# A change to a kernel

A Trainium2 kernel in raw Bass. Each change is traced through the code before it is run; then its result is given, and at the end why.

## The inputs

From the reference program:

~~~python
D_MODEL = 1024
BATCH = 1
SEQ = 256
DEPTH = 2
DEC_BATCH = 1
DEC_SEQ = 256
PAST_LEN = 128
N_EVEN = (DEPTH + 1) // 2
N_ODD = DEPTH // 2
EPS = 1e-6
SSD_HEADS = 16
SSD_HEAD_DIM = 64
SSD_INNER = SSD_HEADS * SSD_HEAD_DIM
SSD_GROUPS = 2
SSD_HPG = SSD_HEADS // SSD_GROUPS
SSD_STATE = 128
SSD_CONV = 3
SSD_CHUNK = 128
SSD_CONV_DIM = SSD_INNER + 2 * SSD_GROUPS * SSD_STATE
MLA_HEADS = 8
MLA_Q_LORA = 256
MLA_KV_LORA = 128
MLA_NOPE = 128
MLA_ROPE = 64
MLA_V = 128
MLA_QBLOCK = 128
ROPE_THETA = 10000.0
EVEN_IN = SSD_INNER + SSD_CONV_DIM + 2 * SSD_HEADS + MLA_Q_LORA + MLA_KV_LORA + MLA_ROPE
EVEN_MIX = SSD_INNER + MLA_HEADS * MLA_V
GLA_HEADS = 4
GLA_KEY = D_MODEL // 2
GLA_VAL = D_MODEL
GLA_HK = GLA_KEY // GLA_HEADS
GLA_HV = GLA_VAL // GLA_HEADS
GLA_GATE_RANK = 16
GLA_GATE_NORM = 16.0
GLA_CHUNK = 64
ODD_IN = 2 * GLA_KEY + 2 * GLA_VAL + 2 * GLA_GATE_RANK
D_FF = 2816
FFN_CONV = 3
kernel_name = 'hybrid_ssd_mla_gla_encoder'
~~~

The reference program's inputs, by name, type and shape:

~~~text
x_prompt: float32 [1, 256, 1024]
x_sample: float32 [1, 256, 1024]
hyb_w_in: float32 [1, 1024, 3040]
ssd_conv_w: float32 [1, 3, 1536]
ssd_conv_b: float32 [1, 1536]
ssd_a_log: float32 [1, 2, 16]
ssd_dt_bias: float32 [1, 2, 16]
ssd_d: float32 [1, 16]
ssd_norm_w: float32 [1, 1024]
mla_q_norm_w: float32 [1, 256]
mla_w_qb: float32 [1, 256, 1536]
mla_kv_norm_w: float32 [1, 128]
mla_w_kvb: float32 [1, 128, 2048]
hyb_w_out: float32 [1, 2048, 1024]
gla_w_in: float32 [1, 1024, 3104]
gla_w_gk2: float32 [1, 2, 16, 512]
gla_b_gk: float32 [1, 2, 512]
gla_norm_w: float32 [1, 256]
gla_w_out: float32 [1, 1024, 1024]
ffn_w_in: float32 [2, 1024, 5632]
ffn_conv_w: float32 [2, 3, 5632]
ffn_conv_b: float32 [2, 5632]
ffn_w_out: float32 [2, 2816, 1024]
norm_w: float32 [2, 4, 1024]
~~~

## The kernel

This version passes the check below. Parts that the changes do not touch are left out, as marked.

~~~python
from contextlib import ExitStack
import concourse.bass as bass
import numpy as np
from concourse import mybir
F32, F32R = mybir.dt.float32, mybir.dt.float32r
ACT, ALU, AX = mybir.ActivationFunctionType, mybir.AluOpType, mybir.AxisListType
P = 128
D = 1024
KD = D // P
SEQ, NREQ = 256, 2
T = SEQ * NREQ
NBLK = T // P
EPS = 1e-6
HEADS, HDIM = 16, 64
GHEADS = 8
QLORA, NOPE, ROPE, MHEADS = 256, 128, 64, 8
QSCALE = float(NOPE + ROPE) ** -0.5
GLA_HEADS, CH = 4, 64
# ... lines 19 to 21 left out
FF = 2816 // P
# ... lines 23 to 25 left out
BASE, BLOCKS, _at = {}, [], 0
for _n, _c, _k in STREAM:
    BASE[_n] = _at
# ... lines 29 to 32 left out
WIDE = [(BASE["hout"] + 4, BASE["gin"] + 9), (BASE["gout"] + 3, TOTAL)]
def _slots():
    had, seen = {s: s - 2 * SLOTS for s in range(SLOTS)}, [0] * MORE_SLOTS
    slot, after, loads, split_at = [], [], [], {}
# ... lines 37 to 52 left out
LATE = {0: (7,), 1: (7,), 2: (6, 7), 3: (7,)}
# ... lines 54 to 56 left out
PAIRS = KD // 2
# ... lines 58 to 61 left out
for _n, _c in [("norm", 64), ("cw", 36), ("cb", 12), ("dtb", 1), ("alog", 1), ("dskip", 8), ("ssdn", 8), ("qn", 2),
# ... lines 63 to 68 left out
def build_program(nc, x_in, w_stream, w_gk, params, consts, rope, glac, out):
    ctx = ExitStack()
    with ctx:
        sems = {}
        def sem(name):
            if name not in sems:
                sems[name] = ctx.enter_context(nc.semaphore(name))
            return sems[name]
        def sb(name, cols, dtype=F32, stack=ctx, parts=P):
            return stack.enter_context(nc.sbuf_tensor(name, [parts, cols], dtype))
        xres = sb("xres", KD * T)
        raw, wlo, whi = [], [], []
        def slot(i, stack):
            with ExitStack() as s:
# ... lines 83 to 90 left out
        with ExitStack() as s:
            xtok_late = sb("xtok1", NBLK * T, F32, s)
        with ExitStack() as s:
            vp1 = sb("vp1", NBLK * 2 * P, F32, s)
            prob1 = sb("prob1", 4 * SEQ, F32, s)
        with ExitStack() as s:
            kk1 = sb("kk1", NREQ * NCH * SEQ, F32, s)
        cbuf = [sb(f"cbuf{i}", T) for i in range(4)]
        par = sb("par", NPARAM)
        ident = sb("ident", P)
        ones = sb("ones", SEQ)
        small = sb("small", 16)
        with ExitStack() as s:
            xw_hi = sb("xw_hi", KD * T, F32R, s)
            xw_lo = sb("xw_lo", KD * T, F32R, s)
# ... lines 106 to 114 stand in the diff
            gsq = [sb(f"gsq{i}", T, F32, s) for i in range(4)]
            kk3 = sb("kk3", NREQ * NCH * SEQ, F32, s)
            att = [sb(f"att{i}", NREQ * 2 * SEQ, F32, s) for i in range(2)]
        sb("xw_region", 2 * KD * T)
        with ExitStack() as s:
            zbuf = sb("zbuf", KD * T, F32, s)
            mq = sb("mq", 4 * T, F32, s)
            co_hi = sb("co_hi", MHEADS * T, F32R, s)
            co_lo = sb("co_lo", MHEADS * T, F32R, s)
            cosin = sb("cosin", 2 * T, F32, s)
            cst = sb("cst", NCONST - P, F32, s)
# ... lines 126 to 132 stand in the diff
                sqbuf = [sb(f"sqbuf{i}", T, F32, q) for i in range(2)]
            with ExitStack() as q:
                m_hyb = sb("m_hyb", KD * T, F32, q)
            with ExitStack() as q:
                qn_hi = sb("qn_hi", 2 * T, F32R, q)
# ... lines 138 to 144 left out
                vp0 = sb("vp0", NBLK * 2 * P, F32, q)
# ... lines 146 to 149 left out
        with ExitStack() as s:
            sb("zbuf_mq", 12 * T, F32, s)
            ebuf = [sb(f"ebuf{i}", 3 * T, F32, s) for i in range(2)] + [ebuf2, ebuf3]
            cbm = sb("cbm", 4 * 3 * SEQ, F32, s)
# ... lines 154 to 162 stand in the diff
            sb("to_kk0", 592, F32, s)
            for i in range(SLOTS, MORE_SLOTS):
                slot(i, s)
        with ExitStack() as s:
            sqx_ffn = sb("sqx_ffn", KD * T, F32, s)
        with ExitStack() as s:
            with ExitStack() as q:
# ... lines 170 to 173 left out
            with ExitStack() as q:
                vtok = sb("vtok", NBLK * D, F32, q)
                with ExitStack() as q2:
                    qt2 = sb("qt2", T, F32, q2)
                    ek2 = sb("ek2", T, F32, q2)
                    qt3 = sb("qt3", T, F32, q2)
                    sb("to_gl_slice_4", 2 * T, F32, q2)
                    ek3 = sb("ek3", T, F32, q2)
# ... lines 182 to 184 left out
                gsum = sb("gsum", 4 * NBLK, F32, q)
                with ExitStack() as q2:
                    qx = [sb(f"qx{i}", NREQ * P, F32, q2) for i in range(2)]
                    diag = sb("diag", 4 * P, F32, q2)
                wgk = sb("wgk", 2 * 4 * P, F32, q)
                wsel = sb("wsel", P, F32, q)
                with ExitStack() as q2:
                    qx += [sb(f"qx{i}", NREQ * P, F32, q2) for i in (2, 3)]
# ... lines 193 to 198 left out
            with ExitStack() as q:
                m_gla = sb("m_gla", KD * T, F32, q)
        bank = [ctx.enter_context(nc.psum_tensor(f"bank{i}", [P, T], F32)) for i in range(8)]
        def ck(t, c, n=1):
            return t[:, bass.ds(c * T, n * T)]
# ... lines 204 to 207 left out
        def prm(name, c=0):
            return par[:, bass.ds(PCOLS[name] + c, 1)]
# ... lines 210 to 219 left out
        PER_HALF |= {"res_t": NREQ * PAIRS, "res_x": NREQ * PAIRS}
        PER_NORM = {"res_hi": NREQ * KD, "res_lo": NREQ * KD, "res_sq": NREQ * PAIRS, "res_red": NREQ, "res_ss": 1,
# ... lines 222 to 229 left out
        w_hi, w_lo, mm = sem("w_hi"), sem("w_lo"), sem("mm_block")
# ... lines 231 to 233 left out
        def load(sp, f):
# ... lines 235 to 237 left out
            elif f in (WIDE[1][0], WIDE[1][0] + 1):
                sp.wait_ge(sem("gla_s"), 2 * GLA_HEADS)
            elif f >= SLOTS:
                sp.wait_ge(mm, AFTER[f] + 1)
# ... lines 242 to 247 left out
        def lo(eng, engine, f):
            s, n = SLOT[f], BLOCKS[f][3] * P
            eng.wait_ge(w_hi, f + 1)
            engine.tensor_tensor(wlo[s][:, 0:n], raw[s][:, 0:n], whi[s][:, 0:n].bitcast(F32),
                                 ALU.subtract).then_inc(w_lo, 1)
# ... lines 253 to 264 left out
        def product(pe, f, out_ap, a_hi, a_lo, kts=None, k0=0, w0=0, start=True, stop=True, by_chunk=None, r=None,
# ... lines 266 to 269 left out
            for k in range(kts):
# ... lines 271 to 277 left out
                if frees_last and k == 0:
                    first.then_inc(mm, 1)
                if beside and done + k + 1 in beside:
                    beside[done + k + 1]()
            if last_of_block:
                last.then_inc(mm, 1)
# ... lines 284 to 329 left out
        def pe_out_sums(pe, k, r):
            pe.wait_ge(sem("out_acc"), of("out_acc", k) + EARLY[k] - 1)
            pe.wait_ge(sem("out_lsq"), of("out_lsq", k) + len(LATE[k]) * (r + 1))
            for b in (2 * r, 2 * r + 1):
                parts = [sqacc] + [cbuf[2 + i] for i in range(len(LATE[k]))]
# ... lines 335 to 342 left out
        def pe_group(pe, k, name, banks):
            base = BASE[name]
            for r in range(NREQ):
                for c in range(KD):
                    pe.wait_ge(sem("res_lo"), of("res_lo", k) + r * KD + c + 1)
                    for j in range(GROUP[k]):
# ... lines 349 to 352 left out
                        if r == 1 and c == KD - 1:
                            last.then_inc(mm, 1)
# ... lines 355 to 367 left out
        def act_out(act, k, m_tile, between=None):
            name, per = OUT[k]
            base = BASE[name]
            for c in range(EARLY[k]):
# ... lines 372 to 374 left out
                act.wait_ge(mm, base + (c + 1) * per)
# ... lines 376 to 379 left out
                nc.scalar.activation(ck(m_tile, c), obank(k, c)[:], ACT.Copy,
                                     scale=prm("norm", m_norm(k) + c)).then_inc(sem("out_m"), 1)
            his(act, base + EARLY[k] * per)
            nc.scalar.activation(small[:, k + 1:k + 2], prm("eps"), ACT.Sqrt)
            def late(r):
                for i, c in enumerate(LATE[k]):
# ... lines 386 to 391 left out
                    nc.scalar.activation(ckr(m_tile, c, r)[:, 0], late_bank(k, c, r), ACT.Copy,
                                         scale=prm("norm", m_norm(k) + c)).then_inc(sem("out_m"), 1)
            def deviation(r):
                act.wait_ge(sem("out_ss"), of("out_ss", k) + r + 1)
                nc.scalar.activation(small[:, 8 + 2 * r:10 + 2 * r], bank[7][:, 2 * r:2 * r + 2], ACT.Sqrt,
                                     bias=prm("eps"), scale=1.0 / D).then_inc(sem("out_sd"), 1)
# ... lines 398 to 409 left out
        def act_res_high(act, k, r, c0, c1):
            for c in range(c0, c1):
                act.wait_ge(sem("res_x"), of("res_x", k) + r * PAIRS + c // 2 + 1)
                nc.scalar.activation(ckr(xw_hi, c, r)[:, 0], ckr(xres, c, r)[:, 0], ACT.Copy,
                                     scale=prm("norm", x_norm(k) + c)).then_inc(sem("res_hi"), 1)
# ... lines 415 to 418 left out
        def act_res_rstd(act, k, at):
            act.wait_ge(sem("res_ss"), of("res_ss", k) + 1)
            nc.scalar.activation(small[:, 12:16], bank[7][:, 4:8], ACT.Sqrt, bias=prm("eps"),
                                 scale=1.0 / D).then_inc(sem("res_sd"), 1)
# ... lines 423 to 459 left out
        def dve_res(dve, k, m_tile):
# ... lines 461 to 463 left out
            def scale(r, i):
# ... lines 465 to 471 left out
            def add(r, i):
# ... lines 473 to 489 left out
        def dve_res_low(dve, k, r, c):
            dve.wait_ge(sem("res_hi"), of("res_hi", k) + r * KD + c + 1)
            nc.vector.scalar_tensor_tensor(out=ckr(xw_lo, c, r)[:, 0], in0=ckr(xres, c, r)[:, 0],
                                           scalar=prm("norm", x_norm(k) + c), in1=ckr(xw_hi, c, r)[:, 0].bitcast(F32),
                                           op0=ALU.mult, op1=ALU.subtract).then_inc(sem("res_lo"), 1)
        def dve_res_rstd(dve, k, sqx):
            for r in range(NREQ):
                dve.wait_ge(sem("res_sq"), of("res_sq", k) + (r + 1) * PAIRS)
                nc.vector.tensor_reduce(of_request(sqacc, r),
                                        sqx[:].rearrange("p (c r s) -> p r s c", c=KD, r=NREQ)[:, r], AX.X,
                                        ALU.add).then_inc(sem("res_red"), 1)
# ... lines 501 to 503 left out
        def act_start(act):
            hi(act, 0)
            act.wait_ge(sem("par_in"), 16)
            for r in range(NREQ):
                for c in range(KD):
                    if c % 2 == 0:
                        act.wait_ge(sem(f"x_in{r * PAIRS + c // 2}"), 16)
                    nc.scalar.activation(ckr(xw_hi, c, r)[:, 0], ckr(xres, c, r)[:, 0], ACT.Copy,
                                         scale=prm("norm", x_norm(-1) + c)).then_inc(sem("res_hi"), 1)
# ... lines 513 to 531 left out
        def dve_taps(dve, src, dst, w, n, of, center, taps, count):
            dve.wait_ge(sem(center), count + 1)
            nc.vector.scalar_tensor_tensor(out=req(dst[:])[:, :, 1:SEQ], in0=req(src[:])[:, :, 0:SEQ - 1],
                                           scalar=prm(w, of), in1=req(dst[:])[:, :, 1:SEQ], op0=ALU.mult,
                                           op1=ALU.add).then_inc(sem(taps), 1)
            dve.wait_ge(sem(taps), 2 * count + 1)
            nc.vector.scalar_tensor_tensor(out=req(dst[:])[:, :, 0:SEQ - 1], in0=req(src[:])[:, :, 1:SEQ],
                                           scalar=prm(w, of + 2 * n), in1=req(dst[:])[:, :, 0:SEQ - 1], op0=ALU.mult,
                                           op1=ALU.add).then_inc(sem(taps), 1)
# ... lines 541 to 553 left out
        def act_fin(act, l):
            base = BASE[f"fin{l}"]
            for t in range(FF):
                for u in range(2):
# ... lines 558 to 560 left out
                    nc.scalar.activation(cbuf[u][:], ubuf[u][:], ACT.Identity, bias=prm(f"fb{l}", u * FF + t),
                                         scale=prm(f"fw{l}", 2 * FF + u * FF + t)).then_inc(sem("fin_mid"), 1)
# ... lines 563 to 567 left out
                nc.scalar.activation(cbuf[2][:], cbuf[0][:], ACT.Gelu_apprx_tanh).then_inc(sem("fin_gelu"), 1)
# ... lines 569 to 571 left out
                nc.scalar.activation(ck(g_hi, t), cbuf[3][:], ACT.Copy).then_inc(sem("fin_hi"), 1)
        def dve_fin(dve, l):
            base = BASE[f"fin{l}"]
            def low(t):
                dve.wait_ge(sem("fin_hi"), of("fin_hi", l) + t + 1)
                nc.vector.tensor_tensor(ck(g_lo, t), cbuf[3][:], ck(g_hi, t).bitcast(F32), ALU.subtract).then_inc(
                    sem("fin_lo"), 1)
            for t in range(FF):
                for u in range(2):
                    j = 2 * t + u
                    dve.wait_ge(mm, base + j + 1)
# ... lines 583 to 594 left out
                nc.vector.tensor_tensor(cbuf[3][:], cbuf[2][:], cbuf[1][:], ALU.mult).then_inc(
# ... lines 596 to 607 left out
        def pe_hin(pe):
            base = BASE["hin"]
            pe_start(pe, [hbank(j) for j in range(3)])
            def block(j):
                if j == 22:
                    pe.wait_ge(sem("cb_set"), 16)
# ... lines 614 to 636 left out
        def act_hin(act):
            base = BASE["hin"]
            def conv(t, ft):
                for u in range(2):
# ... lines 641 to 644 left out
                    nc.scalar.activation(cbuf[u][:], ubuf[u][:], ACT.Identity, bias=prm("cb", c),
                                         scale=prm("cw", 12 + c)).then_inc(sem("hin_mid"), 1)
                for u in range(2):
# ... lines 648 to 650 left out
                    nc.scalar.activation(ck(xbc, c), cbuf[u][:], ACT.Silu).then_inc(sem("hin_silu"), 1)
# ... lines 652 to 665 left out
            act.wait_ge(sem("dt_dve"), 9)
            act.dma_start(at_both[64:128, :].bitcast(F32), at_lo[:].bitcast(F32)).then_inc(sem("at_in"), 16)
            turns(act, SIDE, Z0, conv)
            for j in range(2 * Z0, 24):
                gate(j)
                i = j - TURN0
                if 0 <= i < NBLK:
                    act.wait_ge(sem("xs_T"), 2 * i + 1)
                    nc.scalar.activation(xtok[0][:, i * T:(i + 1) * T], bank[4][:],
                                         ACT.Copy).then_inc(sem("xtok_act"), 1)
# ... lines 676 to 678 left out
        def dve_hin(dve):
            base = BASE["hin"]
            for j in range(4):
                dve.wait_ge(mm, base + j + 1)
                scaled(dve, ck(mq, j), hbank(j)).then_inc(sem("hin_u"), 1)
# ... lines 684 to 686 left out
            def conv(t, ft):
                for u in range(2):
                    c = 2 * t + u - 4
                    dve.wait_ge(mm, base + 2 * t + u + 1)
# ... lines 691 to 693 left out
                for u in range(2):
                    c = 2 * t + u - 4
                    dve_taps(dve, ubuf[u], cbuf[u], "cw", 12, c, "hin_mid", "hin_taps", c)
# ... lines 697 to 701 left out
            for j in range(2 * Z0, 24):
                u = j % 2
                dve.wait_ge(mm, base + j + 1)
# ... lines 705 to 707 left out
                    dve.wait_ge(sem("hin_zsilu"), j - 17)
                scaled(dve, ubuf[u][:], hbank(j)).then_inc(sem("hin_u"), 1)
                if j < 2 * Z0 + 2:
                    dve_mla_rstd(dve, u)
# ... lines 712 to 721 stand in the diff
                    dve_mask(dve, 0)
                if j == 22:
                    dve_mask(dve, 1)
                    dve_least(dve, 2)
                    dve_mask(dve, 2)
# ... lines 727 to 743 stand in the diff
                                 bias=prm("dtb")[0:64]).then_inc(sem("dt_act"), 1)
            act.wait_ge(sem("dt_act"), 1)
            nc.scalar.activation(cbuf[2][0:64, :], cbuf[2][0:64, :], ACT.Exp, scale=-1.0).then_inc(sem("dt_act"), 1)
            nc.scalar.activation(small[0:64, 0:1], prm("alog")[0:64], ACT.Exp).then_inc(sem("dt_act"), 1)
# ... lines 748 to 756 stand in the diff
                ins.then_inc(sem("dt_dve"), 1)
            def done(k):
                dve.wait_ge(sem("dt_dve"), k)
            dve.wait_ge(sem("dt_act"), 4)
            done(1)
            step(nc.vector.tensor_tensor(dt_f, dt_f, cbuf[3][0:64, :], ALU.add))
            done(2)
            step(nc.vector.tensor_scalar(dta_f, dt_f, small[0:64, 0:1], -1.0, ALU.mult, ALU.mult))
            done(3)
            for r in range(NREQ):
                f = slice(r * SEQ, (r + 1) * SEQ)
                step(nc.vector.tensor_tensor_scan(out=a_f[0:32, f], data0=ones[0:32, 0:SEQ], data1=dta_f[0:32, f],
                                                  initial=0.0, op0=ALU.mult, op1=ALU.add))
                step(nc.vector.tensor_tensor_scan(out=a_f[32:64, f][:, ::-1], data0=ones[32:64, 0:SEQ],
                                                  data1=dta_f[32:64, f][:, ::-1],
                                                  initial=0.0, op0=ALU.mult, op1=ALU.add))
            done(7)
# ... lines 774 to 792 stand in the diff
        def pe_x_turn(pe, i):
            if i == 0:
                pe.wait_ge(sem("hin_silu"), 12)
            else:
                pe.wait_ge(sem("xtok_act"), i)
                pe.wait_ge(sem("xtok_dve"), i)
# ... lines 799 to 804 left out
            if i:
                pe.wait_ge(sem("cb_set"), 4 * i)
# ... lines 807 to 811 left out
                                        ck(xbc, 10 + g)[:, r * SEQ:(r + 1) * SEQ], start=True, stop=True)
            last.then_inc(sem("cb_mm"), 1)
        def dve_x_turn(dve, i):
            g, r = i // 2, i % 2
# ... lines 816 to 824 stand in the diff
                dve_mla_scale(dve)
# ... lines 826 to 847 stand in the diff
            def add_square(c):
                pool.wait_ge(sem("ssd_sq"), c + 1)
                if c % 4:
                    if c % 4 > 1:
# ... lines 852 to 894 stand in the diff
                                               in1=bank[4 + c % 2][:], op0=ALU.mult, op1=ALU.add).then_inc(
                                                   sem("ssd_y"), 1)
                dve.wait_ge(sem("ssd_y"), 2 * c + 1)
                nc.vector.tensor_tensor(ck(zbuf, c), ck(zbuf, c), ck(xbc, c), ALU.mult).then_inc(sem("ssd_y"), 1)
            for n in range(HEADS):
                if n + 3 < HEADS:
# ... lines 901 to 908 stand in the diff
        def dve_group_rstd(dve, g):
# ... lines 910 to 934 stand in the diff
                if c >= 3:
                    act.wait_ge(sem("ssd_acc"), group_adds(c - 2))
                nc.scalar.activation(group_rstd[c // 4][:] if c % 4 == 0 else sqbuf[c % 2][:], ck(zbuf, c),
# ... lines 938 to 946 stand in the diff
        def act_group_deviation(act):
            for g in range(2):
                act.wait_ge(sem("ssd_ss"), g + 1)
                nc.scalar.activation(group_rstd[g][:], bank[6 + g][:], ACT.Sqrt, bias=prm("eps"),
                                     scale=2.0 / D).then_inc(sem("ssd_sd"), 1)
        def beside(n):
            return () if n == 0 else (KD - 2, KD - 1) if n == MHEADS - 1 else (n - 1,)
        def dve_ssd_norm(dve, c):
            dve.wait_ge(sem("ssd_rs"), c // 4 + 1)
            nc.vector.tensor_tensor(ck(zbuf, c), ck(zbuf, c), group_rstd[c // 4][:], ALU.mult).then_inc(
                sem("ssd_n"), 1)
        def act_ssd_high(act, c):
            act.wait_ge(sem("ssd_n"), c + 1)
            nc.scalar.activation(ck(xw_hi, c), ck(zbuf, c), ACT.Copy, scale=prm("ssdn", c)).then_inc(
                sem("ssd_hi"), 1)
        def dve_ssd_low(dve, c):
            dve.wait_ge(sem("ssd_hi"), c + 1)
            nc.vector.scalar_tensor_tensor(out=ck(xw_lo, c), in0=ck(zbuf, c), scalar=prm("ssdn", c),
                                           in1=ck(xw_hi, c).bitcast(F32), op0=ALU.mult,
                                           op1=ALU.subtract).then_inc(sem("ssd_lo"), 1)
        def pe_spread(pe, n, first=False):
# ... lines 968 to 1000 stand in the diff
                if n + 3 < HEADS:
                    pe_spread(pe, n + 3)
                if n == HEADS - 1:
                    pe_mla_prep(pe)
# ... lines 1005 to 1009 left out
                        sem("ssd_ss"), 1)
        def act_mla_squares(act):
            act.wait_ge(sem("hin_u"), 4)
            for i in range(3):
# ... lines 1014 to 1020 stand in the diff
                                     scale=1.0 / n).then_inc(sem("mla_sd"), 1)
        def pe_mla_squares(pe):
            pe.wait_ge(sem("mla_sq"), 3)
            sq = [ebuf[1][:, i * T:(i + 1) * T] for i in range(3)]
# ... lines 1025 to 1027 left out
        def dve_mla_rstd(dve, i):
            dve.wait_ge(sem("mla_sd"), i + 1)
            nc.vector.reciprocal(cbuf[2 + i][:], cbuf[2 + i][:]).then_inc(sem("mla_rs"), 1)
        def dve_mla_scale(dve):
            for i in range(3):
                dve.wait_ge(sem("mla_rs"), min(i, 1) + 1)
                nc.vector.tensor_tensor(ck(mq, 1 + i), ck(mq, 1 + i), cbuf[2 + min(i, 1)][:],
                                        ALU.mult).then_inc(sem("mla_n"), 1)
        def act_mla_prep(act):
            act.wait_ge(sem("mla_n"), 3)
            act.wait_ge(sem("ssd_y"), 8)
            for i in range(2):
                nc.scalar.activation(ck(qn_hi, i), ck(mq, 2 + i), ACT.Copy, scale=prm("qn", i)).then_inc(
                    sem("mla_hi"), 1)
            act.wait_ge(sem("ssd_y"), 12)
            nc.scalar.activation(ckv_hi[:], ck(mq, 1), ACT.Copy, scale=prm("kvn")).then_inc(sem("mla_hi"), 1)
        def dve_mla_low(dve):
            for i, (dst, src, w) in enumerate(((ck(qn_lo, 0), ck(qn_hi, 0), prm("qn", 0)),
                                               (ck(qn_lo, 1), ck(qn_hi, 1), prm("qn", 1)),
                                               (ckv_lo[:], ckv_hi[:], prm("kvn")))):
                dve.wait_ge(sem("mla_hi"), i + 1)
# ... lines 1049 to 1056 stand in the diff
            dve.wait_ge(sem("rope_in"), 16)
            dve.wait_ge(sem("mla_kr"), 1)
            for i in range(2):
                nc.vector.tensor_tensor(kr_part[i][:], bank[2 + i][:], cosin[:, i * T:(i + 1) * T],
                                        ALU.mult).then_inc(sem("mla_kd"), 1)
        def dve_mla_prep(dve):
            dve.wait_ge(sem("mla_kd"), 2)
            dve.wait_ge(sem("ssd_y"), 16)
            for u in range(2):
                on = slice(64 * u, 64 * u + 64)
                nc.vector.tensor_tensor(kre[u][on, :], kr_part[0][on, :], kr_part[1][on, :],
                                        ALU.add).then_inc(sem("mla_kd"), 1)
        def pe_mla(pe):
            base = BASE["mla"]
# ... lines 1071 to 1092 left out
            def by_token(i):
# ... lines 1094 to 1123 left out
            def scores(n):
# ... lines 1125 to 1129 left out
                for r in range(NREQ):
                    keys_of = slice(r * SEQ, (r + 1) * SEQ)
                    for qb in range(2):
# ... lines 1133 to 1135 left out
                        if n == 0 and r == 0 and qb == 0:
                            first.then_inc(mm, 1)
# ... lines 1138 to 1151 left out
            def values(n, frees=False):
# ... lines 1153 to 1156 left out
                for r in range(NREQ):
                    pe.wait_ge(sem("mla_pT_dve" if r else "mla_pT_act"), n + 1)
                    for kb in range(2):
# ... lines 1160 to 1163 left out
                        if frees and r == 0 and kb == 0:
                            last.then_inc(mm, 1)
# ... lines 1166 to 1189 left out
        def act_mla(act):
# ... lines 1191 to 1203 left out
            def soft(n):
# ... lines 1205 to 1208 left out
                for i in range(4):
                    nc.scalar.activation(prob[u][:, i * SEQ:(i + 1) * SEQ],
                                         bank[2 + i // 2][:, (i % 2) * SEQ:(i % 2 + 1) * SEQ], ACT.Exp,
                                         bias=stat[:, 16 * u + 4 + i:16 * u + 5 + i], scale=QSCALE,
# ... lines 1213 to 1247 left out
        def dve_mla(dve):
            def rope(i):
# ... lines 1250 to 1256 left out
                nc.vector.tensor_tensor(qr[:], ubuf[0][:], cosin[:, 0:T], ALU.mult).then_inc(sem("mla_qr"), 1)
            def rotated(i):
                dve.wait_ge(sem("mla_g"), 8 * i + 8)
                nc.vector.tensor_tensor(ubuf[1][:], bank[4][:], cosin[:, T:2 * T], ALU.mult).then_inc(sem("mla_qr"), 1)
                dve.wait_ge(sem("mla_qr"), 3 * i + 2)
                nc.vector.tensor_tensor(qr[:], qr[:], ubuf[1][:], ALU.add).then_inc(sem("mla_qr"), 1)
            def top(n):
# ... lines 1264 to 1269 left out
                nc.vector.tensor_scalar(stat[:, 16 * u + 4:16 * u + 8], stat[:, 16 * u:16 * u + 4], -QSCALE, None,
                                        ALU.mult).then_inc(sem("mla_nm"), 1)
# ... lines 1272 to 1398 left out
        def dve_carries(dve):
            chunks = gl[:].rearrange("p (d i c x) -> p d i c x", d=2, i=GLA_HEADS * NREQ, c=NCH)
            pairs = carry[:].rearrange("p (d i j) -> p d i j", d=2, j=8)
            for d in range(2):
                own, other = (6, 7) if d == 0 else (7, 6)
# ... lines 1404 to 1414 left out
            def add(d, to, a, c, x, n=1):
# ... lines 1416 to 1506 left out
        def dve_zero_keys(dve, n):
            d = n % 2
            for c in ((0, 2) if d == 0 else (1, 3)):
                s0 = CH * (c + 1) if d == 0 else CH * (c - 1)
                nc.vector.memset(kks(n)[:, :, c * SEQ + s0:c * SEQ + s0 + CH], 0.0).then_inc(sem("kk_zero"), 1)
        def dve_keys(dve, n):
# ... lines 1513 to 1520 left out
            step = SEQ + CH
            if d == 0:
                own = kks(n)[:, :, 0:3 * step].rearrange("p r (c y) -> p r c y", y=step)[:, :, :, 0:CH]
                first, other = 0, 3
            else:
                own = kks(n)[:, :, CH:].rearrange("p r (c y) -> p r c y", y=step)[:, :, :, SEQ:]
# ... lines 1527 to 1532 left out
            for c in range(NCH):
                if cross(d, c):
                    s0, m, j = cross(d, c)
                    to = kks(n)[:, :, c * SEQ + s0 * CH:c * SEQ + (s0 + m) * CH].rearrange(
# ... lines 1537 to 1646 left out
        def act_gla(act):
# ... lines 1648 to 1665 left out
            def deviation(hd):
                act.wait_ge(sem("gla_ss"), hd + 1)
                at = slice(hd * NBLK, (hd + 1) * NBLK)
                nc.scalar.activation(gsum[:, at], bank[7][:, at], ACT.Sqrt, bias=prm("eps"),
                                     scale=1.0 / (2 * P)).then_inc(sem("gla_sd"), 1)
# ... lines 1671 to 1703 left out
        def dve_gla(dve):
            dve.wait_ge(mm, BASE["gin"] + 25)
            def gated(hd):
                dve.wait_ge(sem("gla_spread"), hd + 1)
                for w in range(2):
                    c = 2 * hd + w
                    if hd:
                        dve.wait_ge(sem("gla_fin"), 2 * c - 2)
                    nc.vector.scalar_tensor_tensor(out=ubuf[w][:], in0=ck(gqkv, 8 + c), scalar=prm("glan", w),
                                                   in1=rstd_bank(hd)[:], op0=ALU.mult, op1=ALU.mult).then_inc(
                                                       sem("gla_fin"), 1)
                    dve.wait_ge(sem("gla_fin"), 2 * c + 1)
                    nc.vector.tensor_tensor(ck(gg, c), ck(gg, c), ubuf[w][:], ALU.mult).then_inc(sem("gla_fin"), 1)
# ... lines 1717 to 1777 left out
        def pool_gla(pool):
            def squares(hd):
                pool.wait_ge(sem("gla_osq"), 2 * hd + 2)
                s0, s1 = gsq[2 * (hd % 2)], gsq[2 * (hd % 2) + 1]
# ... lines 1782 to 1893 left out
def _layout(i):
# ... lines 1895 to 1902 left out
    cols = np.concatenate([misc, kv0 + a(P), q0 + a(QLORA), 1024 + a(1536), a(1024)])
    sample["hin"] = _tiles(i["hyb_w_in"][0], cols)
# ... lines 1905 to 1950 left out
def _constants():
# ... lines 1952 to 1958 left out
    src = np.where(half < ROPE // 2, n + ROPE // 2, n - ROPE // 2)
# ... lines 1960 to 1987 left out
~~~

## The check

Each version is built for the chip and then run in the instruction-level simulator with its race detector on. The run must end, and the outputs must be finite and agree with the reference within bounds. A version can fail by a data race, a semaphore race, a deadlock, NaN or inf, wrong values, a read of memory that it has not written, or a refusal by the build. The simulator fills memory that was never written with NaN and refuses most reads of bytes that still belong to an earlier tile.

## Change 1, to the kernel above

~~~diff
--- before.py
+++ after.py
@@ -106,9 +106,6 @@
         with ExitStack() as s:
             m_ffn = sb("m_ffn", KD * T, F32, s)
         with ExitStack() as s:
-            xdt = [None, None] + [sb(f"xdt{p}", 2 * NBLK * P, F32, s) for p in range(2, PAIRS * 2)]
-            ebuf3 = sb("ebuf3", 3 * T, F32, s)
-        with ExitStack() as s:
             kr_part = [sb(f"kr_part{i}", T, F32, s) for i in range(2)]
         with ExitStack() as s:
             sb("to_xw_chunk_4", 4 * T, F32, s)
@@ -126,7 +123,7 @@
             with ExitStack() as q:
                 with ExitStack() as q2:
                     sb("xs_chunks", 8 * T, F32, q2)
-                    xdt[0:2] = [sb(f"xdt{p}", 2 * NBLK * P, F32, q2) for p in range(2)]
+                    ebuf3 = sb("ebuf3", 3 * T, F32, q2)
                 xbc = sb("xbc", 12 * T, F32, q)
                 xtok = [sb("xtok0", NBLK * T, F32, q), xtok_late]
                 ebuf2 = sb("ebuf2", 3 * T, F32, q)
@@ -154,9 +151,7 @@
             at_both = sb("at_both", T, F32R, s)
             at_lo = sb("at_lo", T, F32R, s, 64)
             ident_r = sb("ident_r", 64, F32R, s)
-            sb("to_dtt", 512 - 64, F32, s)
-            dtt = sb("dtt", NBLK * 64, F32, s)
-            acol = sb("acol", NBLK * 64, F32, s)
+            cols = sb("cols", NBLK * 2 * 64, F32, s)
         with ExitStack() as s:
             g_hi = sb("g_hi", FF * T, F32R, s)
             g_lo = sb("g_lo", FF * T, F32R, s)
@@ -712,10 +707,7 @@
                 if 0 <= j - TURN0 < NBLK:
                     dve_x_turn(dve, j - TURN0)
                 if j == 20:
-                    dve.wait_ge(sem("xtok_act"), NBLK)
-                    dve.wait_ge(sem("dt_dve"), 12)
-                    dve_xdt(dve, 0)
-                    dve_xdt(dve, 1)
+                    dve.wait_ge(sem("cb_set"), 16)
                 if j == 21:
                     dve_least(dve, 0)
                     dve_least(dve, 1)
@@ -727,17 +719,15 @@
         def pool_hin(pool):
             for at in range(BASE["hin"], BASE["hin"] + 22):
                 los(pool, at)
-            pool.wait_ge(sem("cb_mm"), NBLK)
-            pool.wait_ge(sem("xtok_act"), NBLK)
-            pool.wait_ge(sem("dt_dve"), 12)
-            pool_xdt(pool, 0, 1)
-            pool_xdt(pool, 1, 1)
+            pool.wait_ge(sem("cb_set"), 16)
             pool_mask(pool, 0)
             pool_mask(pool, 1)
             los(pool, BASE["hin"] + 22)
             pool_mask(pool, 2)
         group_rstd = [rstd, sqacc]
         dt_f, dta_f, a_f = (ebuf[0][0:64, i * T:(i + 1) * T] for i in range(3))
+        u_f = dta_f
+        DT_LEAST = 1e-30
         def act_dt(act):
             act.wait_ge(sem("hin_u"), 1)
             nc.scalar.activation(cbuf[2][0:64, :], mq[0:64, 0:T], ACT.Abs,
@@ -748,9 +738,11 @@
             act.wait_ge(sem("dt_act"), 3)
             nc.scalar.activation(cbuf[3][0:64, :], cbuf[2][0:64, :], ACT.Ln,
                                  bias=ones[0:64, 0:1]).then_inc(sem("dt_act"), 1)
+            act.wait_ge(sem("dt_dve"), 2)
+            nc.scalar.activation(cbuf[2][0:64, :], dt_f, ACT.Ln).then_inc(sem("dt_act"), 1)
         def dve_dt_first(dve):
             dve.wait_ge(sem("hin_u"), 1)
-            nc.vector.tensor_scalar(dt_f, mq[0:64, 0:T], prm("dtb")[0:64], 0.0, ALU.add, ALU.max).then_inc(
+            nc.vector.tensor_scalar(dt_f, mq[0:64, 0:T], prm("dtb")[0:64], DT_LEAST, ALU.add, ALU.max).then_inc(
                 sem("dt_dve"), 1)
         def dve_dt(dve):
             def step(ins):
@@ -774,19 +766,15 @@
             step(nc.vector.tensor_copy(at_both[0:64, :], a_f))
             done(8)
             step(nc.vector.tensor_tensor(at_lo[:], a_f, at_both[0:64, :].bitcast(F32), ALU.subtract))
+            dve.wait_ge(sem("dt_act"), 5)
+            step(nc.vector.tensor_tensor(u_f, cbuf[2][0:64, :], a_f, ALU.subtract))
         def dve_dt_by_token(dve):
             dve.wait_ge(sem("dt_T"), 1)
-            by_token = bank[2][:].rearrange("p (b w n) -> p b w n", b=NBLK, w=2)
-            nc.vector.tensor_copy(dtt[:].rearrange("p (b n) -> p b n", b=NBLK), by_token[:, :, 0, :]).then_inc(
-                sem("dt_dve"), 1)
-            acol4 = acol[:].rearrange("p (b n) -> p b n", b=NBLK)
-            nc.vector.tensor_copy(acol4[:, :, 0:32], by_token[:, :, 1, 0:32]).then_inc(sem("dt_dve"), 1)
-            nc.vector.tensor_scalar(acol4[:, :, 32:64], by_token[:, :, 1, 32:64], -1.0, None, ALU.mult).then_inc(
-                sem("dt_dve"), 1)
+            nc.vector.tensor_copy(cols[:], bank[2][:]).then_inc(sem("dt_dve"), 1)
         def pe_dt_turn(pe):
-            pe.wait_ge(sem("dt_dve"), 7)
+            pe.wait_ge(sem("dt_dve"), 10)
             for b in range(NBLK):
-                for w, src in enumerate((dt_f, a_f)):
+                for w, src in enumerate((a_f, u_f)):
                     last = nc.tensor.transpose(bank[2][:, b * P + w * 64:b * P + w * 64 + 64],
                                                src[:, b * P:(b + 1) * P], ident[0:64, 0:64])
             last.then_inc(sem("dt_T"), 1)
@@ -816,9 +804,10 @@
             dve.wait_ge(sem("xs_T"), 2 * i + 2)
             nc.vector.tensor_copy(xtok[1][:, i * T:(i + 1) * T], bank[5][:]).then_inc(sem("xtok_dve"), 1)
             dve.wait_ge(sem("cb_mm"), i + 1)
-            for d, a, b, s0 in ((0, 0, 256, 0), (0, 256, 384, 384), (1, 0, 128, 0), (1, 128, 384, 256)):
-                at = ((g * 2 + d) * 2 + r) * 384
-                nc.vector.tensor_tensor(cbm[:, at + a:at + b], bank[6][:, s0:s0 + b - a],
+            for d, a, b, s0, to in ((0, 0, 256, 0, 128), (0, 256, 384, 384, 640), (1, 0, 128, 0, 0),
+                                    (1, 128, 384, 256, 384)):
+                at = (2 * g + r) * HEAD_COLS + to
+                nc.vector.tensor_tensor(cbm[:, at:at + b - a], bank[6][:, s0:s0 + b - a],
                                         con("maskB" if d else "maskF", 384)[:, a:b],
                                         ALU.mult).then_inc(sem("cb_set"), 1)
             if i == 0:
@@ -826,22 +815,20 @@
             if i == 2:
                 for h in (slice(0, 64), slice(64, 128)):
                     nc.vector.tensor_copy(ident_r[h, :], ident[h, h]).then_inc(sem("ident_r_set"), 1)
-        def xdt_part(engine, d, p):
-            f0 = d * NBLK * P
-            dt = dtt[:].rearrange("p (b n) -> p b n", b=NBLK)[:, :, d * 32 + 2 * p:d * 32 + 2 * p + 2]
-            return engine.tensor_tensor(
-                xdt[p][:, f0:f0 + NBLK * P].rearrange("p (b h e) -> p b h e", b=NBLK, e=HDIM),
-                xtok[p // 4][:].rearrange("p (b q h e) -> p b q h e", b=NBLK, q=4, h=2)[:, :, p % 4],
-                dt.unsqueeze(3).broadcast_to([P, NBLK, 2, HDIM]), ALU.mult)
-        def dve_xdt(dve, p):
-            xdt_part(nc.vector, 0, p).then_inc(sem("xdt_dve"), 1)
-        def pool_xdt(pool, p, d):
-            xdt_part(nc.gpsimd, d, p).then_inc(sem("xdt_pool"), 1)
+        HEAD_COLS = 768
+        OFF = tuple((r, d, 1 - d, 256 + 128 * d) for r in range(NREQ) for d in range(2))
+        OWN = tuple((r, d, s, 512 * s + P * (1 - d)) for r in range(NREQ) for s in range(2) for d in range(2))
+        def own_parts(t, r):
+            return t.rearrange("p (r s x) -> p r s x", r=NREQ, s=3)[:, r, 0::2]
         def pool_mask(pool, n):
-            v, at = n % 4, (n // 8) * 3 * T + 768
-            pool.wait_ge(sem("ssd_exp"), 2 * n + 2)
-            nc.gpsimd.tensor_tensor(ebuf[v][:, 768:1536], ebuf[v][:, 768:1536], cbm[:, at:at + 768],
+            e = ebuf[n % 4][:].rearrange("p (r x) -> p r x", r=NREQ)[:, :, 256:512]
+            m = cbm[:, (n // 8) * 3 * T:(n // 8 + 1) * 3 * T]
+            pool.wait_ge(sem("ssd_exp"), 12 * n + 4)
+            nc.gpsimd.tensor_tensor(e, e, m.rearrange("p (r x) -> p r x", r=NREQ)[:, :, 256:512],
                                     ALU.mult).then_inc(sem("ssd_mb"), 1)
+            e = own_parts(ebuf[n % 4][:], 1)
+            pool.wait_ge(sem("ssd_exp"), 12 * n + 12)
+            nc.gpsimd.tensor_tensor(e, e, own_parts(m, 1), ALU.mult).then_inc(sem("ssd_mb"), 1)
         def group_adds(c):
             return c - c // 4
         def pool_ssd(pool):
@@ -852,43 +839,32 @@
                         pool.wait_ge(sem("ssd_acc"), group_adds(c) - 1)
                     acc = group_rstd[c // 4]
                     nc.gpsimd.tensor_tensor(acc[:], acc[:], sqbuf[c % 2][:], ALU.add).then_inc(sem("ssd_acc"), 1)
-            pool.wait_ge(mm, BASE["hin"] + 24)
-            pool_xdt(pool, 2, 1)
-            pool_xdt(pool, 3, 1)
             los(pool, BASE["mla"] - 1)
-            pool.wait_ge(sem("xtok_dve"), NBLK)
-            pool_xdt(pool, 4, 0)
-            pool_xdt(pool, 4, 1)
             for n in range(3, HEADS):
                 pool_mask(pool, n)
-                if n < 9:
-                    pool_xdt(pool, 5 + (n - 3) // 2, (n - 3) % 2)
-                if n % 2 == 0 and n >= 8:
-                    add_square((n - 8) // 2)
-            for c in range(KD - 4, KD):
+                if n % 2 == 0 and n >= 6:
+                    add_square((n - 6) // 2)
+            for c in range(KD - 3, KD):
                 add_square(c)
-        TILES = [[(r, s, a, b, l0) for r in range(NREQ) for s, a, b, l0 in t]
-                 for t in (((0, 0, 256, 0), (1, 256, 384, P)), ((0, 0, 128, 0), (1, 128, 384, 0)))]
         def abank(n, d):
             return bank[2 * (1 - n % 2) + d]
         def dve_least(dve, n):
-            v = n % 4
             dve.wait_ge(sem("a_mm"), 2 * n + 2)
             if n >= 4:
                 dve.wait_ge(sem("y_mm"), n - 3)
-            for r, s, a, b, l0 in TILES[1]:
-                nc.vector.tensor_scalar(ebuf[v][:, 768 + r * 384 + a:768 + r * 384 + b],
-                                        abank(v, 1)[:, r * SEQ + l0:r * SEQ + l0 + b - a],
-                                        acol[:, bass.ds((2 * r + s) * 64 + 32 + n, 1)], 0.0, ALU.add,
+            a_s = cols[:].rearrange("p (r s w n) -> p r s w n", r=NREQ, s=2, w=2)[:, :, :, 0]
+            for d in range(2):
+                e = ebuf[n % 4][:].rearrange("p (r x) -> p r x", r=NREQ)[:, :, P * (1 - d):P * (1 - d) + 640]
+                nc.vector.tensor_tensor(e.rearrange("p r (s x) -> p r s x", x=P)[:, :, 0::4],
+                                        abank(n, d)[:].rearrange("p (r s x) -> p r s x", r=NREQ, s=2),
+                                        a_s[:, :, :, 32 * d + n].unsqueeze(3).broadcast_to([P, NREQ, 2, P]),
                                         ALU.min).then_inc(sem("ssd_min"), 1)
         def dve_mask(dve, n):
-            v, at = n % 4, (n // 8) * 3 * T
-            dve.wait_ge(sem("ssd_exp"), 2 * n + 1)
-            nc.vector.tensor_tensor(ebuf[v][:, 0:768], ebuf[v][:, 0:768], cbm[:, at:at + 768],
+            dve.wait_ge(sem("ssd_exp"), 12 * n + 8)
+            e = own_parts(ebuf[n % 4][:], 0)
+            nc.vector.tensor_tensor(e, e, own_parts(cbm[:, (n // 8) * 3 * T:(n // 8 + 1) * 3 * T], 0),
                                     ALU.mult).then_inc(sem("ssd_m"), 1)
         def dve_ssd(dve):
-            dve_xdt(dve, 2)
-            dve_xdt(dve, 3)
             def gated(c):
                 dve.wait_ge(sem("y_mm"), 2 * c + 2)
                 nc.vector.scalar_tensor_tensor(out=ck(xbc, c), in0=ck(xbc, c), scalar=prm("dskip", c),
@@ -901,8 +877,8 @@
                     dve_least(dve, n + 3)
                 if 1 <= n < HEADS - 2:
                     dve_mask(dve, n + 2)
-                if n % 2 and n >= 3:
-                    gated((n - 3) // 2)
+                if n % 2 == 0 and n:
+                    gated((n - 2) // 2)
             dve_mla_low(dve)
             dve_mla_rotated(dve)
             gated(KD - 1)
@@ -910,25 +886,19 @@
             dve.wait_ge(sem("ssd_sd"), g + 1)
             nc.vector.reciprocal(group_rstd[g][:], group_rstd[g][:]).then_inc(sem("ssd_rs"), 1)
         def act_exps(act, n):
-            v = n % 4
             act.wait_ge(sem("a_mm"), 2 * n + 2)
             if n == 0:
-                act.wait_ge(sem("dt_dve"), 12)
-            if n == 3:
-                act.wait_ge(mm, BASE["hin"] + 24)
+                act.wait_ge(sem("dt_dve"), 11)
             if n >= 4:
                 act.wait_ge(sem("y_mm"), n - 3)
-            for r, s, a, b, l0 in TILES[0]:
-                nc.scalar.activation(ebuf[v][:, r * 384 + a:r * 384 + b],
-                                     abank(v, 0)[:, r * SEQ + l0:r * SEQ + l0 + b - a], ACT.Relu, scale=-1.0,
-                                     bias=acol[:, bass.ds((2 * r + s) * 64 + n, 1)]).then_inc(
-                                         sem("ssd_rel"), 1)
-            act.wait_ge(sem("ssd_rel"), 4 * n + 4)
-            nc.scalar.activation(ebuf[v][:, 0:768], ebuf[v][:, 0:768], ACT.Exp, scale=-1.0).then_inc(
-                sem("ssd_exp"), 1)
-            act.wait_ge(sem("ssd_min"), 4 * n + 4)
-            nc.scalar.activation(ebuf[v][:, 768:1536], ebuf[v][:, 768:1536], ACT.Exp).then_inc(
-                sem("ssd_exp"), 1)
+            for r, d, s, at in OFF + OWN:
+                if (r, d, s, at) == OWN[0]:
+                    act.wait_ge(sem("ssd_min"), 2 * n + 2)
+                e = ebuf[n % 4][:, r * HEAD_COLS + at:r * HEAD_COLS + at + P]
+                own = at < 256 or at >= 512
+                nc.scalar.activation(e, e if own else abank(n, d)[:, r * SEQ + P * (1 - s):r * SEQ + P * (2 - s)],
+                                     ACT.Exp, bias=cols[:, bass.ds((2 * r + s) * P + 64 + 32 * d + n, 1)]).then_inc(
+                                         sem("ssd_exp"), 1)
         def act_ssd(act):
             def square(c):
                 act.wait_ge(sem("ssd_y"), 2 * c + 2)
@@ -938,9 +908,8 @@
                                      ACT.Square).then_inc(sem("ssd_sq"), 1)
             for n in range(3, HEADS):
                 act_exps(act, n)
-                if n % 2 and n >= 7:
-                    square((n - 7) // 2)
-            square(KD - 3)
+                if n % 2 and n >= 5:
+                    square((n - 5) // 2)
             act_mla_prep(act)
             square(KD - 2)
             square(KD - 1)
@@ -968,33 +937,31 @@
             v = n % 2
             if first:
                 pe.wait_ge(sem("ident_r_set"), 2)
-                pe.wait_ge(sem("dt_dve"), 12)
+                pe.wait_ge(sem("dt_dve"), 11)
                 pe.wait_ge(sem("at_in"), 16)
             else:
-                pe.wait_ge(sem("ssd_rel"), 4 * n - 4)
-                pe.wait_ge(sem("ssd_min"), 4 * n - 4)
+                pe.wait_ge(sem("ssd_exp"), 12 * n - 20)
+                pe.wait_ge(sem("ssd_min"), 2 * n - 2)
             for d in range(2):
                 pick = ident_r[:, 32 * d + n:32 * d + n + 1].to_broadcast([P, P])
                 nc.tensor.matmul(abank(v, d)[:], pick, at_both[:], start=True, stop=True).then_inc(sem("a_mm"), 1)
         def pe_ssd(pe):
             def y(n):
                 c, u = n // 2, n % 2
-                if u == 0 and c < 4:
-                    pe.wait_ge(sem("xdt_dve"), c + 1)
-                    pe.wait_ge(sem("xdt_pool"), c + 1)
-                elif u == 0:
-                    pe.wait_ge(sem("xdt_pool"), 2 * c - 2)
+                if n == 0:
+                    pe.wait_ge(sem("xtok_act"), NBLK)
+                    pe.wait_ge(sem("xtok_dve"), NBLK)
                 pe.wait_ge(sem("ssd_m"), n + 1)
-                pe.wait_ge(sem("ssd_mb"), n + 1)
+                pe.wait_ge(sem("ssd_mb"), 2 * n + 2)
                 if c >= 2 and u == 0:
                     pe.wait_ge(sem("ssd_y"), 2 * c - 3)
                 for r in range(NREQ):
-                    parts = ((0, 0, 0, 0, 256), (1, 1, 0, 128, 384), (0, 1, P, 256, 384), (1, 0, 0, 0, 128))
-                    for i, (d, s, l0, a, b) in enumerate(parts):
-                        at, x_at = (d * 2 + r) * 384, (d * NBLK + 2 * r + s) * P + u * HDIM
+                    for i, (s, l0, at, w) in enumerate(((0, 0, 128, 256), (1, 0, 384, 256), (0, 0, 0, 128),
+                                                        (1, P, 640, 128))):
+                        e_at, x_at = r * HEAD_COLS + at, (2 * r + s) * T + (c % 4) * P + u * HDIM
                         last = nc.tensor.matmul(bank[4 + c % 2][u * HDIM:(u + 1) * HDIM,
-                                                                r * SEQ + l0:r * SEQ + l0 + b - a],
-                                                xdt[c][:, x_at:x_at + HDIM], ebuf[n % 4][:, at + a:at + b],
+                                                                r * SEQ + l0:r * SEQ + l0 + w],
+                                                xtok[c // 4][:, x_at:x_at + HDIM], ebuf[n % 4][:, e_at:e_at + w],
                                                 start=i == 0, stop=i == 3)
                 last.then_inc(sem("y_mm"), 1)
             for n in range(HEADS):
@@ -1014,7 +981,7 @@
                 nc.scalar.activation(ebuf[1][:, i * T:(i + 1) * T], ck(mq, 1 + i), ACT.Square).then_inc(
                     sem("mla_sq"), 1)
         def act_mla_deviation(act):
-            act.wait_ge(sem("dt_dve"), 2)
+            act.wait_ge(sem("dt_dve"), 10)
             for i, n in enumerate((P, QLORA)):
                 act.wait_ge(sem("mla_ss"), i + 1)
                 nc.scalar.activation(cbuf[2 + i][:], bank[6 + i][:], ACT.Sqrt, bias=prm("eps"),
@@ -1049,8 +1016,8 @@
                 nc.vector.scalar_tensor_tensor(out=dst, in0=ck(mq, 1 + (i + 1) % 3), scalar=w, in1=src.bitcast(F32),
                                                op0=ALU.mult, op1=ALU.subtract).then_inc(sem("mla_lo"), 1)
         def pe_mla_prep(pe):
-            pe.wait_ge(sem("ssd_rel"), 4 * HEADS - 4)
-            pe.wait_ge(sem("ssd_min"), 4 * HEADS - 4)
+            pe.wait_ge(sem("ssd_exp"), 12 * HEADS - 20)
+            pe.wait_ge(sem("ssd_min"), 2 * HEADS - 2)
             nc.tensor.matmul(bank[2][:], con("seldup"), ck(mq, 0), start=True, stop=True)
             nc.tensor.matmul(bank[3][:], con("selrot"), ck(mq, 0), start=True, stop=True).then_inc(sem("mla_kr"), 1)
         def dve_mla_rotated(dve):
~~~

### Trace

1. The diff, in order.
- SBUF: `xdt` goes. `ebuf3` moves behind `xs_chunks`, over part of `xbc`. `dtt` and `acol` become `cols`, 512 columns.
- `dve_hin` and `pool_hin`: the xdt work goes, and `cb_set` >= 16 comes in.
- dt chain: `u_f = dta_f`, `DT_LEAST`, a Ln on ACT, one more DVE step. `dve_dt_by_token` becomes one copy, and the PE transposes now take a and u.
- `cbm` gets the layout (2g+r)*768 + to.
- New `HEAD_COLS`, `OFF`, `OWN`, `own_parts`. The masks are split anew and `ssd_exp` counts 12 a head.
- `dve_least` covers both directions, and `act_exps` makes 12 exponentials a head.
- The `gated`, `square` and `add_square` places shift by a head or two.
- `pe_spread`, `y` and `pe_mla_prep` get new waits; `y` uses `xtok` as weights.
- `act_mla_deviation` waits `dt_dve` 10.

2. Place of `ebuf3`. `xs_chunks` takes 8T = 4096 columns, so `ebuf3` is at 4096 to 5632 of the stack, which is `xbc` chunks 8, 9 and 10. Does head 3 overwrite B or C before the CB products read them? The last CB product precedes the head spreads on PE, and matmuls complete in order. Head 3 waits `a_mm` >= 8 on both ACT and DVE, and spread 3 is issued from `pe_ssd`. Later, `gated(c)` reads chunks 0 to 7 only. Closed by `act.wait_ge(sem("a_mm"), 2 * n + 2)`.

3. Count of `dt_dve`: first 1, add 2, dta 3, four scans 7, `at_both` 8, `at_lo` 9, u 10, by-token copy 11. `pe_dt_turn` waits 10, the spread waits 11, and the side DMA waits 9. `dve_dt` waits `dt_act` 5 for the Ln, and the Ln waits `dt_dve` 2, reached after `dt_act` 4. No cycle. `u_f` overwrites dta after `done(7)`, when the scans have finished. The Ln writes `cbuf[2]` after `dt_act` 4 has been met through `dt_dve` 2, so its earlier reader is done. `act_mla_deviation` then overwrites `cbuf[2]` only after 10, the read of the Ln. DT_LEAST keeps Ln away from zero.

4. `cols` takes bank 2 as copied: block b = 2r+s at b*128, first 64 columns a, next 64 u = ln(dt) - a. The bias index `(2 * r + s) * P + 64 + 32 * d + n` is u of direction d, source block s. `dve_least` takes w = 0, which is a. The sum min(a_l, a_s) + u_s gives dt_s times exp(min(a_l - a_s, 0)), the old value with dt folded in. Using `xtok` in place of `xdt` is then right.

5. Layout of one request's 768 columns, from the `cbm` loop. The old `TILES` state the meaning: d=0 has source 0 over l 0..255 and source 1 over l 128..255; d=1 has source 0 over l 0..127 and source 1 over l 0..255. New places:
- 0: d1, source 0, l block 0
- 128: d0, source 0, l block 0
- 256: d0, source 0, l block 1
- 384: d1, source 1, l block 0
- 512: d1, source 1, l block 1
- 640: d0, source 1, l block 1

The products in `y` agree: (s0, l0 0, at 128, w 256), (s1, 0, 384, 256), (s0, 0, 0, 128), (s1, P, 640, 128).

6. `OWN`: at = 512s + 128(1-d). d0s0 128, d1s0 0, d0s1 640, d1s1 512. All match. In `dve_least` the view starts at 128(1-d), is 640 long, and blocks 0 and 4 are taken: 128 and 640 for d=0, 0 and 512 for d=1. Match.

7. `OFF = tuple((r, d, 1 - d, 256 + 128 * d) ...)`. For d=0: s = 1, at = 256. The place 256 must hold source 0, l block 1. The instruction reads `abank(n, 0)[:, r*SEQ + P*(1-s)]` = r*SEQ + 0, l block 0, with the bias of block 2r+1. Is some other line using the swapped sense? The mask at 256 is CB of source 0 and l block 1, and `y` multiplies it by `xtok` of block 2r+0 into l 128..255. So the sense is not swapped anywhere else. For d=1: s = 0, at = 384, reading l block 1 with block 0's u, while source 1, l block 0 is needed. Both off-blocks hold the wrong pair.

8. Magnitude of that error. The forward sum a falls with l, since dta = -dt*exp(alog). The block computed is exp(a_l - a_s)*dt_s with l in 0..127 and s in 128..255, so the exponent is positive, the sum of |dta| over 1 to 255 steps. The backward one is the mirror image, also positive. No minimum is applied to `OFF`. Overflow needs a sum above about 88, an average |dta| above about 0.35 at the longest distance. The values of `alog` and `dtb` are not printed. For dt of order 0.1 and exp(alog) of several units, or dt near ln 2 with exp(alog) near 1, it is passed. On the chip the infinite entries would be multiplied by `cbm`, and the matmul would then spread inf or NaN into `bank[4 + c % 2]`. With small rates they stay finite and the outputs are merely wrong.

9. Waits on the masks. OFF gives counts 12n+1..4, OWN of r=0 5..8, r=1 9..12. `pool_mask` waits 12n+4 for 256:512 and 12n+12 for r=1; `dve_mask` waits 12n+8 for r=0. `y` waits `ssd_m` n+1 and `ssd_mb` 2n+2. Head 0: 4, 8, 12; head 15: 184, 188, 192. All of 768 columns of both requests are masked once. `pe_spread` reuse waits 12n-20 = 12(n-2)+4, the last bank read of head n-2 by ACT, and `ssd_min` 2n-2, the last by DVE. Closed.

10. Bank reads. `act_exps` OFF and `dve_least` both read `abank(n, 0)` and `abank(n, 1)` after the same `a_mm` count, with nothing between them. Previously ACT had direction 0 and DVE direction 1. The Trainium skill's PSUM page says ScalarE and VectorE reads of one bank and quadrant at once collide, reads against reads included. On the chip this is a hazard. Whether the race detector counts two reads is not shown by the code; it stays a possible B.

11. Pacing. `gated(c)` follows least(2c+5) and needs `y_mm` 2c+2; ACT `square(c)` at n = 2c+5 needs `ssd_y` 2c+2; pool adds at n = 2c+6. Squares 0..5 run in the loop, then 6 and 7. Pool adds 0..4 run in the loop, then 5..7. Each points back to an earlier head, so no cycle appears. `pe_mla_prep` waits 172 of 192, the OFF reads of head 14, whose banks 2 and 3 it takes. Closed.

12. Weighing. The certain fault is the source index in `OFF`: every head gets a growing exponential from the wrong block pair instead of a decaying one. The sums over up to 255 steps most likely pass the fp32 range, so inf, then NaN, is expected before a comparison of values. Finite wrong values are the alternative, and the shared bank reads a lesser one.

Verdict before the run: it produces NaN or inf (chance of passing: 4 in 100).

### Result

The version failed with a data race.

~~~text
PsumBankConflict: PSUM bank conflict (core 0): Activation READ(bank2) and the earlier DVE READ(bank2) both use PSUM bank 2, partitions 0-31, and nothing orders them: the earlier instruction is DVE instruction #107 and engine Activation is only synchronized with DVE instructions through #106.
Prior Instruction I-3336 : DVE TensorTensor wait:S[a_mm]>=2 out=[dt.float32@ebuf0_set+128:[[1536, 128], [768, 2], [512, 2], [1, 128]]] in=[dt.float32@bank2_set:[[512, 128], [1, 512]], dt.float32@cols_set:[[512, 128], [128, 4], [0, 128]]] op=AluOpType.min  update:S[ssd_min]++1
Current Instruction I-700 : ACT Activation wait:S[dt_dve]>=11 out=[dt.float32@ebuf0_set+256:[[1536, 128], [1, 128]]] in=[dt.float32@bank2_set:[[512, 128], [1, 128]], dt.float32@cols_set+192:[[512, 128], [1, 1]], 1, 0] func=ActivationFunctionType.Exp  update:S[ssd_exp]++1
~~~

## Trying a fix

Step 10 names this hazard. For head 0, DVE #107 is `dve_least`'s first `TensorTensor`, reading `abank(0, 0)`, bank 2; I-700 is the first `OFF` read. The `ssd_min` wait must precede both `OFF` reads per direction. Step 7's wrong source index in `OFF` is mended too.

~~~diff
--- before.py
+++ after.py
@@ -817,5 +817,5 @@
                     nc.vector.tensor_copy(ident_r[h, :], ident[h, h]).then_inc(sem("ident_r_set"), 1)
         HEAD_COLS = 768
-        OFF = tuple((r, d, 1 - d, 256 + 128 * d) for r in range(NREQ) for d in range(2))
+        OFF = tuple((r, d, d, 256 + 128 * d) for r in range(NREQ) for d in range(2))
         OWN = tuple((r, d, s, 512 * s + P * (1 - d)) for r in range(NREQ) for s in range(2) for d in range(2))
         def own_parts(t, r):
@@ -892,7 +892,6 @@
             if n >= 4:
                 act.wait_ge(sem("y_mm"), n - 3)
+            act.wait_ge(sem("ssd_min"), 2 * n + 2)
             for r, d, s, at in OFF + OWN:
-                if (r, d, s, at) == OWN[0]:
-                    act.wait_ge(sem("ssd_min"), 2 * n + 2)
                 e = ebuf[n % 4][:, r * HEAD_COLS + at:r * HEAD_COLS + at + P]
                 own = at < 256 or at >= 512
~~~

`ssd_min` at 2n+2 puts both DVE reads of head n before ACT's four. The spread of head n+2 waits for 12n+4, so later DVE reads follow them. `dve_least(n)` needs nothing from head n on ACT, hence no new cycle. With s = d, places 256 and 384 get the pairs that `y` uses and decaying exponents. Counts and space stay. The risk is a fault later in the run, perhaps resting on left-out lines around the moved `ebuf3`. Chance of passing: 85 in 100.

The patched version passed the check.

The pass confirms both edits together; neither was run alone, nor was the patched version run on a chip. The race is cured with more order than needed: the first `OFF` read, of direction 0, waits for 2n+2 where 2n+1 would do; the direction 1 read behind it needs 2n+2. "must precede" is too strong: `dve_least` could instead wait on `ssd_exp` after ACT's reads. That was not run, and whether it closes a cycle in `act_hin` rests on left-out lines.

## Why change 1 failed

The deciding rule is in the Trainium skill's PSUM page: two engines on one bank and quadrant at once collide, reads against reads included. Before the change, ACT read `abank(v, 0)` and DVE `abank(v, 1)`, so the banks differed. A chip would be exposed too: where the reads overlap, that page gives status 1004 and mostly wrong data. That these two overlap in time was not run.

The trace in hindsight. Step 10 found the exact pair, then left it as "a possible B" because "Whether the race detector counts two reads is not shown by the code". The page it cited includes reads against reads. The missing order is certain on every schedule, and it arises at head 0, before any output exists. Step 12 therefore ranked it wrongly as "a lesser one".

Step 7's second fault is real by the printed layout, and the patched version mends it with s = d. No run tested it alone. Step 8 makes overflow depend on unprinted rates, yet step 12 says the sums "most likely pass the fp32 range"; that was not shown. Finite wrong values were as open. The counts in steps 3, 9 and 11 hold on recount.

To carry over. When a change makes two of TensorE, ScalarE and VectorE access one PSUM bank and quadrant, reads against reads included, look for an order between the two accesses, by one semaphore wait or a chain of them. A shared wait on the producing matmul does not order two readers, and an unordered pair ranks above an error that shows only when the outputs are compared.
